# A change to a kernel

A Trainium2 kernel in raw Bass. Each change is traced through the code before it is run; then its result is given, and at the end why.

## The inputs

From the reference program:

~~~python
D_MODEL = 1024
BATCH = 1
SEQ = 512
DEPTH = 2
HEAD_DIM = 64
N_Q_HEADS = 8
N_KV_HEADS = 2
ATTN_WIDTH = N_Q_HEADS * HEAD_DIM
KV_WIDTH = N_KV_HEADS * HEAD_DIM
LRU_HEADS = 4
LRU_WIDTH = LRU_HEADS * HEAD_DIM
CONV_GROUPS = 4
CONV_WIDTH = CONV_GROUPS * HEAD_DIM
MIX_WIDTH = ATTN_WIDTH + LRU_WIDTH + CONV_WIDTH
IN_SPLITS = (ATTN_WIDTH, KV_WIDTH, KV_WIDTH, LRU_WIDTH, LRU_WIDTH, CONV_WIDTH, CONV_WIDTH, CONV_WIDTH)
IN_PROJ_WIDTH = sum(IN_SPLITS)
WINDOW = 128
BLOCK = 128
LRU_CONV_K = 4
SHORT_CONV_K = 3
LRU_C = 8.0
D_FF = ((8 * D_MODEL // 3 + 127) // 128) * 128
N_SUBLAYERS = 3
N_MOD = 3 * N_SUBLAYERS
EPS = 1e-6
NEG_INF = -1e30
GRID_W = 64
CTX_LEN = 256
N_MIXERS = 4
QBLOCK = 128
ROPE_BASE = 10000.0
LN_EPS = 1e-5
RMS_EPS = 1e-6
NEG_INF_2 = -1e30
DEEPNORM_ALPHA = (2.0 * DEPTH) ** 0.25
DEEPNORM_BETA = (8.0 * DEPTH) ** -0.25
MLA_HEADS = 16
MLA_NOPE_DIM = 64
MLA_ROPE_DIM = 32
MLA_V_DIM = 64
MLA_Q_LORA = 384
MLA_KV_LORA = 256
NA_HEADS = 16
NA_ROWS = 8
def setup_inputs(seed=0):
    out = dict(first_inputs(seed))
    for name, value in second_inputs(seed + 1).items():
        if name != "x":
            out[name + "_2"] = value
    return out
def setup_inputs(seed=0):
    import zlib
    import numpy as np
    out = dict(_drawn_inputs(seed))
    spreads = {}
    factors = {'attn_sinks': 2.971,
     'lru_gate_a_b': 8.0,
     'lru_gate_x_b': 8.0,
     'g_final': 2.831,
     'ctx_2': 5.454,
     'ada_b_2': 8.0,
     'ffn_conv_b_2': 37.583,
     'mla_q_norm_2': 8.0,
     'mla_kv_norm_2': 8.0,
     'mla_w_qb_2': 4.497,
     'na_rpb_2': 64.0}
    for name, (base, spread) in spreads.items():
        noise = np.random.default_rng([zlib.crc32(name.encode()), seed]).standard_normal(out[name].shape)
        drawn = base * np.exp(spread * noise) if base else spread * noise
        out[name] = jnp.asarray(drawn.astype(out[name].dtype))
    for name, factor in factors.items():
        out[name] = (out[name] * factor).astype(out[name].dtype)
    return out
~~~

## The kernel

This version passes the check below. Parts that the changes do not touch are left out, as marked.

~~~python
import numpy as np
import concourse.bass as bass
from concourse import mybir
F32 = mybir.dt.float32
F32R = mybir.dt.float32r
ACT = mybir.ActivationFunctionType
ALU = mybir.AluOpType
AX_X = mybir.AxisListType.X
ds = bass.ds
P = 128
D = 1024
S = 512
C = 256
KD = D // P
# ... lines 15 to 17 left out
HALVES = ((0, 12), (12, FC - 12))
# ... lines 19 to 25 left out
NQ, HD = 8, 64
# ... lines 27 to 30 left out
T = C + S
# ... lines 32 to 35 left out
GRID, NA_ROWS, NA_COLS, QC, KC_ = 64, 8, 16, 16, 32
ROWS = S // GRID
WIDE = QC + KC_
BAND = [min(max(j * QC - NA_COLS // 2, 0), GRID - KC_) for j in range(GRID // QC)]
# ... lines 40 to 47 left out
class Chain:
    def __init__(self, eng, sem):
        self.eng, self.sem, self.n = eng, sem, 0
# ... lines 51 to 58 left out
    def loop(self, count, per, body, unroll=0):
        for i in range(unroll):
            body(i, i == count - 1)
        if unroll == count:
            return
        start = self.n - unroll * per
        if count > unroll + 1:
            with self.eng.Fori(unroll, count - 1) as i:
                self.n = start + i * per
                body(i, False)
        self.n = start + (count - 1) * per
        body(count - 1, True)
        assert self.n == start + count * per, (self.n - start - (count - 1) * per, per)
# ... lines 72 to 99 left out
def gu_step(w, half, norm_first, gemv, conv=None, N=S, ctx=False):
    k0, n = HALVES[half]
    wp = weight_panels(w)
    return dict(kind="gu", iters=n // 2, shapes=[(KD, 2 * P)] * 2, n=n, wait_h=norm_first, gemv=gemv, conv=conv, k0=k0, N=N, ctx=ctx,
# ... lines 104 to 113 left out
def dn_step(w, half, gate, gemv, N=S, ctx=False, sums=None):
    k0, nk = HALVES[half]
    wp = weight_panels(w)
    return dict(kind="dn", iters=KD // 2, shapes=[(nk, P)] * 2, nk=nk, gate=gate, gemv=gemv, N=N, ctx=ctx, sums=sums,
                dma=lambda i, j: [(None, wp[:, k0:k0 + nk, ds(j * P + i * (2 * P), P)])],
                totals=dict(down0=KD // 2, down1=KD // 2, **(squares_before_tail(1) if sums == "square" else SUMS[sums])))
def proj_step(dma, gate, gemvs=(), ctx_gate=None, sums=None, order=tuple(range(KD))):
    return dict(kind="proj", iters=2, shapes=[(KD, 2 * P)] * 2, gate=gate, gemvs=list(gemvs), ctx_gate=ctx_gate, sums=sums, order=order, N=S, ctx=False,
                dma=dma, totals=dict(proj0=2, proj1=2, **(squares_before_tail(2) if sums == "square" else SUMS[sums])))
# ... lines 123 to 168 left out
    return dict(kind="mla_in", iters=1, shapes=[(KD, hi - lo) for lo, hi in spans] + [(KD, P)],
                dma=dma,
                totals=dict(low_out=4, low_sq=5, low_sum=2, low_dev=2, low_full=5, low_hi=5, low_lo=5,
                            pe_rot=1, pe_key=1, rope_in=48))
# ... lines 173 to 183 left out
    return dict(kind="mla", iters=n, shapes=[(3, PER * DQ), (2, PER * P)], dma=dma,
                totals=dict(fill_made=11 * n, fill_out=11 * n, q_rot=n,
                            s_made=pairs * n, s_max=units * n, s_exp=units * n, s_shared=units * n,
                            turned0=units * n, turned1=units * n, copied0=units * n, copied1=units * n,
                            s_weighted=pairs * n, s_kept=PER * n))
# ... lines 189 to 194 left out
        kind, n = NA_PANELS[j]
# ... lines 196 to 199 left out
    return dict(kind="na", iters=1, shapes=[(KD, 2 * P)] * len(NA_PANELS), dma=dma,
                totals=dict(fill_made=na_made(32), fill_out=33, bias_in0=PER // 2 * n * 16 * ROWS, bias_in1=PER // 2 * n * 16 * ROWS,
                            bias_made=2 * NA_ALL, na_mask=16, band_in=n * 16 * 4 * ROWS, s_biased=NA_ALL,
                            s_made=NA_ALL, s_max=NA_ALL, s_exp=NA_ALL, turned0=NA_ALL, turned1=NA_ALL,
                            copied0=NA_ALL, copied1=NA_ALL, s_weighted=NA_ALL, s_shared=NA_ALL, s_kept=KD, h_hi=KD, h_ready=KD))
# ... lines 205 to 219 left out
    kind, n = part[0], part[1]
# ... lines 221 to 228 left out
        tot.update(deviation=1)
    if mode == "ln_x":
        tot.update(centred=KD)
# ... lines 232 to 236 left out
        tot.update(x_new=KD)
    if mode in ("rms_h", "mod_h") or then:
        tot.update(h_full=KD, h_hi=KD, h_ready=KD)
    return dict(kind="norm", mode=mode, A=A, B=B, N=N, ctx=ctx, dst=dst, then=then, fused=fused, totals=tot)
# ... lines 241 to 244 left out
        tot.update(half_used=1, half_added=1, squared=2 * n, square_summed=2)
    if g is not None:
        tot.update(x_new=KD)
    return dict(kind="rms", then=then, tail=tail, mods=mods, g=g, totals=tot)
# ... lines 249 to 252 left out
        tot.update(ctx_used=1)
    return dict(kind="ln", tail=tail, A=A, B=B, then=then, totals=tot)
def mods_step(need, lo, hi, plus=(), half=()):
    return dict(kind="mods", need=need, spans=[(lo, hi, lo)] if isinstance(lo, int) else lo, plus=plus, half=half, totals={})
# ... lines 257 to 265 left out
        before = steps[-1] if l else None
# ... lines 267 to 300 left out
    return dict(kind="mixer", iters=1, shapes=[(KD, 2 * P)] * 8, dma=dma, l=l, gemvs=list(gemvs), w=a["w_in"][l],
                totals=dict(in_evac=8, lconv=2, gates_mm=2, gates_r=2, gates_i=2, lru_t=1, lru_m=1, lru_q=1, lru_h=1,
                            gelu=1, y_lru=1, y_sc=1, lam_in=1, lam_exp=1, at_s_read=8, at_s=8, at_max=8, at_exp=8, at_p=8, at_t0=8, at_t1=8, at_pt0=8, at_pt1=8,
                            at_o=8, y_at=4, h_hi=8, h_ready=8, misc_in=160))
# ... lines 305 to 313 left out
def build(nc, a, out, upto=99, probe=False):
# ... lines 315 to 322 left out
    PLAN = plan_block1(a, col)
    PLAN = (PLAN + plan_block2(a, col, PLAN[-1]))[:upto]
    PLAN.append(dict(kind="store", probe=probe, totals=dict(o_tr=4, o_out=4)))
    n_panels, n_gemvs, raw_count = 0, 0, [0, 0]
    for st in PLAN:
        st["shapes"] = st.get("shapes", [])
        st["iters"] = st.get("iters", 0)
        st["p0"] = n_panels
        st["raw0"] = tuple(raw_count)
        st["n_dma"] = [len(st["dma"](0, j)) for j in range(len(st["shapes"]))]
        for j, n in enumerate(st["n_dma"]):
            raw_count[j % 2] += 16 * n * st["iters"]
        n_panels += len(st["shapes"]) * st["iters"]
# ... lines 336 to 339 left out
        n_gemvs += len(st.get("gemvs", ())) + (st["iters"] if st.get("gemv") is not None else 0)
    streams = [st for st in PLAN if st["shapes"]]
    for st, following in zip(streams, streams[1:] + [None]):
        st["following"] = following
    for before, st in zip(PLAN, PLAN[1:]):
        st["pre"] = before if before["kind"] in ("rms", "ln") else None
    totals = Counts()
    for st in PLAN:
# ... lines 348 to 365 left out
    raw = sb("raw", [P, 2, 2048])
    w_hi = sb("w_hi", [P, 2, 2048], F32R)
    w_lo = sb("w_lo", [P, 2, 2048], F32R)
# ... lines 369 to 372 left out
    hid_hi = sb("hid_hi", [P, 12 * S], F32R)
# ... lines 374 to 376 left out
    prod_t = sb("prod_t", [P, 2, S])
# ... lines 378 to 449 left out
    nk = sb("nk", [P, 2, T], at=g_raw_at + 4096)
# ... lines 451 to 463 left out
    ps_g, ps_u, ps_d = ps_all[:, 0:2, :], ps_all[:, 2:4, :], ps_all[:, 4:6, :]
    scaled = ps_all[:, 2:4, 0:HT]
    stats = ps_all[:, 7, :], ps_all[:, 5, :]
    dev_col, r_col, gs_col, ga_col = rstd[:, 0:4], rstd[:, 4:8], rstd[:, 8:8 + KD], rstd[:, 8 + KD:8 + 2 * KD]
    bs_col, gb_col = rstd[:, 40:40 + KD], rstd[:, 48:48 + KD]
    ln_stats = ps_all[:, 5, :], ps_all[:, 7, :]
# ... lines 470 to 476 stand in the diff
    def half(k, h):
        return slice(k * S + h * HT, k * S + (h + 1) * HT)
    def tail_name(t):
        return {"dn": "down", "proj": "proj"}[t["kind"]]
    def tail_bank(t, k, h):
        bank = (5, 4)[h] if t["kind"] == "dn" else (2, 4)[h] + k - (KD - 2)
# ... lines 483 to 487 left out
    def w_view(t, slot, shape):
        nk, n = shape
        return t[:, slot, 0:nk * n].rearrange("p (k n) -> p k n", n=n)
    def ahead(st, i, j, last):
        per = len(st["shapes"])
        if j + 2 < per:
            return st, i, j + 2
        if not last:
            return st, i + 1, j + 2 - per
        f = st["following"]
# ... lines 498 to 503 stand in the diff
        return st["raw0"][j % 2] + i * per + upto
    block_cm = nc.Block()
    block = block_cm.__enter__()
    @block.sync
    def _(sp):
        def load_panel(st, i, j):
            parts = st["dma"](i, j)
            if not (st["p0"] == 0 and isinstance(i, int) and i == 0 and j < 2):
                sp.wait_ge(sem["w_split_lo"], number(st, i, j) - 1)
            for where, ap in parts:
                dst = w_view(raw, j % 2, st["shapes"][j])
# ... lines 515 to 518 left out
                sp.dma_start(dst, ap).then_inc(sem[f"raw_in{j % 2}"], 16)
        def gemv_ap(g, i=0):
# ... lines 521 to 526 left out
            return weight_panels(w[l])[:, :, ds(off + i * GP, GP)]
# ... lines 528 to 535 left out
        def load_biases():
            sp.wait_ge(sem["table_zero"], 1)
            for t in range(2):
                sp.dma_start(table[:, t, 16:47], a["na_rpb_2"][0].rearrange("h m n -> (h m) n")[t * 120:(t + 1) * 120, :]).then_inc(sem["table_in"], 16)
        def spread_biases():
            sp.wait_ge(sem["table_in"], 32)
            for t in range(2):
                for q in range(QC):
                    sp.dma_start(wide[q, t * 120 * WIDE:(t + 1) * 120 * WIDE].rearrange("(m n) -> m n", n=WIDE), table[:, t, 15 - q:15 - q + WIDE]).then_inc(sem["wide_in"], 16)
        early = None
        for st in PLAN:
# ... lines 547 to 556 left out
            elif st["kind"] == "mixer":
# ... lines 558 to 563 left out
                for m, name in enumerate(("lru_gate_a_w", "lru_gate_x_w")):
                    for h in range(4):
                        q = HD * (h % 2)
                        sp.wait_ge(sem["consts"], 5)
# ... lines 568 to 584 left out
            elif st["kind"] == "na":
# ... lines 586 to 593 left out
                def bands(i):
                    sp.wait_ge(sem["fill_out"], b["fill_out"] + (8 * i + 4 if i else 3))
                    for j in range(4):
                        for row in range(ROWS):
                            p0, q0 = (row % 4) * KC_, (row % 2) * GRID + BAND[j]
                            sp.dma_start(nvb[i % 2][p0:p0 + KC_, j, row // 4, :], nv[i % 2][q0:q0 + KC_, 2 + row // 2, :]).then_inc(sem["band_in"], 16)
# ... lines 600 to 602 left out
                sp.wait_ge(sem["wide_in"], 16 * 2 * QC)
# ... lines 604 to 619 left out
            elif st["shapes"] and st["kind"] in ("gu", "dn", "proj", "mla"):
                def one(i, g, loaded=False):
                    for j in range(0 if loaded else len(st["shapes"])):
# ... lines 623 to 633 left out
                if st["kind"] == "proj":
                    one(0, None, st is early)
                    one(1, None)
                    continue
                start = 0
                if st["p0"] == 0:
                    one(0, st.get("gemv"), True)
                    start = 1
                with sp.Fori(start, st["iters"]) as i:
                    one(i, st.get("gemv"))
                if st["p0"] == 0:
# ... lines 645 to 649 left out
        b = PLAN[-1]["base"]
        for t in range(4):
            sp.wait_ge(sem["o_out"], b["o_out"] + t + 1)
            sp.dma_start(out[0].rearrange("(t p) n -> p t n", p=P)[:, t, :], x_out[:, t, :]).then_inc(sem["stored"], 16)
        sp.wait_ge(sem["stored"], 64)
        sp.wait_ge(sem["wide_in"], 16 * 2 * QC)
    @block.gpsimd
    def _(pool):
        pool.memset(mean_m[:, :], 1.0 / D).then_inc(sem["consts"], 1)
        pool.memset(ones[:, :], 1.0).then_inc(sem["consts"], 1)
        pool.memset(eps[:, 0:1], EPS_RMS).then_inc(sem["consts"], 1)
        pool.memset(eps[:, 1:2], EPS_LN).then_inc(sem["consts"], 1)
        pool.memset(gate_w[:, :, :, :], 0.0).then_inc(sem["consts"], 1)
        pool.memset(table[:, :, :], 0.0).then_inc(sem["table_zero"], 1)
        def split_lo(target):
# ... lines 665 to 670 stand in the diff
        def h_low(b, n, k, N, full, to):
            hi, lo = to
            pool.wait_ge(sem["h_hi"], b["h_hi"] + n + 1)
            nc.gpsimd.tensor_tensor(lo[:, k * N:(k + 1) * N], full, hi[:, k * N:(k + 1) * N].bitcast(F32),
                                    ALU.subtract).then_inc(sem["h_ready"], 1)
        split_lo((streams[0], 0, 0))
        split_lo((streams[0], 0, 1))
        for st in PLAN:
# ... lines 679 to 684 left out
            elif st["kind"] == "mixer":
                for j in range(6):
                    split_lo(ahead(st, 0, j, True))
                order = [(4, lt[:, 0, :]), (5, lt[:, 1, :]), (6, sxt[:, 0, :]), (7, sxt[:, 1, :])] + [(i, mq[:, i, :]) for i in range(4)]
                for j in (6, 7):
                    split_lo(ahead(st, 0, j, True))
# ... lines 691 to 698 left out
            elif st["kind"] == "mla_in":
                for j in range(4):
                    split_lo(ahead(st, 0, j, True))
                for k in range(5):
                    pool.wait_ge(sem["low_hi"], b["low_hi"] + k + 1)
                    nc.gpsimd.tensor_tensor(low_lo[:, k, :], low[:, k, :], low_hi[:, k, :].bitcast(F32), ALU.subtract).then_inc(sem["low_lo"], 1)
            elif st["kind"] == "na":
# ... lines 706 to 720 left out
                for j in range(2):
                    split_lo(ahead(st, 0, j, True))
                for u in range(NA_ALL):
                    if u + 2 < NA_ALL:
                        made(u + 2)
                    for part in na_fill(u) or ():
                        if na_ends(part):
                            split_lo(ahead(st, 0, na_panel(part), True))
# ... lines 729 to 731 left out
            elif st["kind"] in ("gu", "dn", "proj", "mla"):
                inner = st.get("inner")
                context = st["kind"] == "dn" and inner and inner["ctx"]
                def one(i, last):
                    for j in range(len(st["shapes"])):
                        split_lo(ahead(st, i, j, last))
# ... lines 738 to 740 left out
                Chain(pool, sem["pool_chain"]).loop(st["iters"], 0, one, unroll=st["iters"] if context else 0)
    def rms_act(st, b, act, split_hi_part):
# ... lines 743 to 754 left out
        def high(n):
            h, k = n // KD, n % KD
            act.wait_ge(sem["h_full"], b["h_full"] + n + 1)
            c0 = st["then"][1] + k
            nc.scalar.activation(h_hi[:, half(k, h)], scaled[:, n % 2, :], ACT.Identity, bias=modc[:, c0:c0 + 1]).then_inc(sem["h_hi"], 1)
        act.wait_ge(sem["consts"], 5)
# ... lines 761 to 766 left out
        follow = tail and ahead(tail, tail["iters"] - 1, 1, True)
        for n in range(2 * KD):
            high(n)
# ... lines 770 to 773 left out
            if tail and n in (3, 6):
                split_hi_part(follow, n // 6)
    def ln_act(st, b, act, split_hi):
# ... lines 777 to 785 left out
        def high(n):
            h, k = n // KD, n % KD
            act.wait_ge(sem["h_full"], b["h_full"] + n + 1)
            nc.scalar.activation(h_hi[:, half(k, h)], scaled[:, n % 2, :], ACT.Identity, bias=bs_col[:, k:k + 1]).then_inc(sem["h_hi"], 1)
# ... lines 790 to 794 left out
        split_hi(ahead(tail, 1, 1, True))
        deviation(0)
        for n in range(2 * KD):
            high(n)
# ... lines 799 to 805 left out
    def mixer_act(st, b, act, split_hi):
        l = st["l"]
        dest = [lx[:, :, :], lg[:, :, :], sct[:, :, :], sxt[:, :, :], sbt[:, :, :], None, mq[:, 0:2, :], mq[:, 2:4, :]]
        def evac(j):
            act.wait_ge(sem["panel_used"], st["p0"] + j + 1)
# ... lines 811 to 816 left out
            split_hi(ahead(st, 0, j, True))
# ... lines 818 to 840 left out
        ins.then_inc(sem["act_chain"], 1)
# ... lines 842 to 846 left out
        def high(n, k, full):
            nc.scalar.activation(h_hi[:, k * S:(k + 1) * S], full, ACT.Copy).then_inc(sem["h_hi"], 1)
# ... lines 849 to 881 left out
    def mla_in_act(st, b, act, split_hi):
# ... lines 883 to 897 left out
        for j in range(3):
            act.wait_ge(sem["panel_used"], st["p0"] + j + 1)
# ... lines 900 to 905 left out
        act.wait_ge(sem["panel_used"], st["p0"] + 4)
# ... lines 907 to 915 left out
        nc.scalar.activation(kr[:, 0:C], low_pe[:, 0:C], ACT.Copy).then_inc(sem["act_chain"], 1)
# ... lines 917 to 926 left out
    def mla_act(st, b, act, split_hi):
        def fill_out(i, name, bank):
            if name is None or name == "rotated":
                return
            if name == "k_odd":
                act.wait_ge(sem["panel_used"], st["p0"] + 2 * i + 2)
# ... lines 933 to 987 left out
        for u in range(U):
# ... lines 989 to 998 left out
            if n in (2, 3):
                split_hi(ahead(st, i, n - 2, i == PASSES - 1))
        keep(U - 1)
    def na_act(st, b, act, split_hi):
        permuted = dict(j=GRID // QC, q=QC)
        def fill_out(f, bank):
# ... lines 1005 to 1007 left out
            if na_ends(parts[-1]):
                act.wait_ge(sem["panel_used"], st["p0"] + na_panel(parts[-1]) + 1)
# ... lines 1010 to 1015 left out
            else:
                for m, part in enumerate(parts):
                    part_ps, c = ps[:, m * C:(m + 1) * C], part[1] % 2
                    if part[0] == "q":
                        ins = nc.scalar.activation(nq[:, c, :].rearrange("p (j r q) -> p r j q", **permuted), ps.rearrange("p (r j q) -> p r j q", **permuted),
                                                   ACT.Copy, scale=HD ** -0.5)
                    elif part[0] == "k":
                        ins = nc.scalar.activation(nk[:, c, C:T], ps, ACT.Copy)
                    elif part[0] == "kc":
                        ins = nc.scalar.activation(nk[:, c, 0:C], part_ps, ACT.Copy)
                    else:
                        ins = nc.scalar.activation(nv[c][:, part[2], :], part_ps, ACT.Copy)
# ... lines 1028 to 1046 left out
        def high(k):
            act.wait_ge(sem["s_kept"], b["s_kept"] + k + 1)
            nc.scalar.activation(h_hi[:, k * S:(k + 1) * S], on_lat[:, k, :], ACT.Copy).then_inc(sem["h_hi"], 1)
        for f, bank in enumerate(NA_BANKS):
            if f == 4:
                split_hi(ahead(st, 0, 0, True))
            fill_out(f, bank)
        split_hi(ahead(st, 0, 1, True))
        exps(0)
        fill_out(NA_FIRST, 7)
        for u in range(NA_ALL):
# ... lines 1058 to 1063 left out
            for part in na_fill(u) or ():
                if na_ends(part):
                    split_hi(ahead(st, 0, na_panel(part), True))
            if u >= 25:
                high(u - 25)
        keep(NA_ALL - 1)
        high(KD - 1)
# ... lines 1071 to 1080 stand in the diff
            nc.scalar.activation(w_view(w_hi, j % 2, st["shapes"][j]), w_view(raw, j % 2, st["shapes"][j]),
                                 ACT.Copy).then_inc(sem["w_split_hi"], 1)
        def split_hi_part(target, part):
            st, i, j = target
            k0, k1 = part * (KD // 2), (part + 1) * (KD // 2)
            if part == 0:
                act.wait_ge(sem[f"raw_in{j % 2}"], raw_need(st, i, j))
                act.wait_ge(sem["panel_used"], number(st, i, j) - 1)
            ins = nc.scalar.activation(w_view(w_hi, j % 2, st["shapes"][j])[:, k0:k1, :], w_view(raw, j % 2, st["shapes"][j])[:, k0:k1, :], ACT.Copy)
            if part:
                ins.then_inc(sem["w_split_hi"], 1)
# ... lines 1092 to 1096 left out
        def norm_deviation(st):
            b, N = st["base"], st["N"]
            act.wait_ge(sem["square_summed"], b["square_summed"] + 1)
            nc.scalar.activation(rstd[:, 0:N], ps_s[:, 0:N], ACT.Sqrt, bias=eps[:, 1:2]).then_inc(sem["deviation"], 1)
# ... lines 1101 to 1104 left out
        for st in PLAN:
# ... lines 1106 to 1108 left out
            if st["kind"] == "load":
# ... lines 1110 to 1121 left out
                split_hi((streams[0], 0, 0))
                split_hi((streams[0], 0, 1))
# ... lines 1124 to 1127 left out
            elif st["kind"] == "norm":
                buf, N = src(st)
                if st["mode"] != "mod_h":
# ... lines 1131 to 1144 left out
                    act.wait_ge(sem["consts"], 5)
# ... lines 1146 to 1149 left out
                        nc.scalar.activation(dst_of(st)[0][:, k * N:(k + 1) * N], full_t[:, k % 2, 0:N], ACT.Copy).then_inc(sem["h_hi"], 1)
            elif st["kind"] == "rms":
                rms_act(st, b, act, split_hi_part)
            elif st["kind"] == "ln":
                ln_act(st, b, act, split_hi)
            elif st["kind"] == "gu":
# ... lines 1156 to 1165 stand in the diff
                        nc.scalar.activation(gate_t[:, :, 0:N], ps_g[:, :, 0:N], ACT.Silu).then_inc(sem["g_read"], 1)
                        split_hi(ahead(st, i, 1, last))
                    else:
                        wc, bc = st["conv"]
                        for c in range(2):
                            cc = st["k0"] + i * 2 + c
                            ins = nc.scalar.activation(gate_t[:, c, 0:N], ps_g[:, c, 0:N], ACT.Identity,
                                                       scale=colv[:, ds(wc + 2 * FC + st["k0"] + FC + c + i * 2, 1)], bias=colv[:, ds(bc + FC + st["k0"] + c + i * 2, 1)])
                        ins.then_inc(sem["g_affine"], 1)
                        act.wait_ge(sem["g_conv"], b["g_conv"] + i + 1)
                        nc.scalar.activation(gate_t[:, :, 0:N], gate_t[:, :, 0:N], ACT.Silu).then_inc(sem["g_read"], 1)
                        split_hi(ahead(st, i, 1, last))
                        act.wait_ge(sem["panel_used"], p0 + i * 2 + 2)
                        act.wait_ge(sem["hid_lo"], hl + i)
                        for c in range(2):
# ... lines 1181 to 1194 stand in the diff
                inner = st.get("inner")
                def one(i, last):
                    for j in range(len(st["shapes"])):
                        if st["sums"] in ("square", "ln") and last and j == 1:
                            break
                        split_hi(ahead(st, i, j, last))
                        if st["sums"] == "square":
# ... lines 1202 to 1204 left out
                            for c in range(per):
                                w = ds(i * (2 * per * N) + (j * per + c) * N, N)
                                nc.scalar.activation(squares.rearrange("p k n -> p (k n)")[:, w], v[:, w], ACT.Square).then_inc(sem["squared"], 1)
                    if inner and inner["ctx"]:
                        if i == 0:
                            norm_deviation(inner)
# ... lines 1211 to 1220 left out
                ch.loop(st["iters"], 0, one, unroll=st["iters"] if inner else 0)
            elif st["kind"] == "mixer":
                mixer_act(st, b, act, split_hi)
            elif st["kind"] == "mla_in":
                mla_in_act(st, b, act, split_hi)
            elif st["kind"] == "mla":
                mla_act(st, b, act, split_hi)
            elif st["kind"] == "na":
                na_act(st, b, act, split_hi)
# ... lines 1230 to 1232 left out
                    nc.scalar.activation(h_hi[:, k * S:(k + 1) * S], (o_lat if st["ctx"] else on_lat)[:, k, :], ACT.Copy).then_inc(sem["h_hi"], 1)
# ... lines 1234 to 1240 left out
    def mixer_pe(st, b, pe, reduce_gemv, triple, first_panel):
        for j in range(8):
            pair = (ps_g, ps_u)[j % 2]
            pe.wait_ge(sem["w_split_lo"], st["p0"] + j + 1)
            if j >= 2:
                pe.wait_ge(sem["in_evac"], b["in_evac"] + j - 1)
            whi, wlo = (w_view(t, j % 2, st["shapes"][j]) for t in (w_hi, w_lo))
            if j == 0:
                first_panel(st, [pair[:, c, :] for c in range(2)]).then_inc(sem["panel_used"], 1)
# ... lines 1250 to 1263 left out
            ins.then_inc(sem["panel_used"], 1)
# ... lines 1265 to 1278 left out
        def scores(h):
            i, g = h // 2, h % 2
            pr = slice(g * HD, (g + 1) * HD)
# ... lines 1282 to 1284 left out
            for n in range(4):
                q = mq[pr, i, n * P:(n + 1) * P]
                o = pair[:, n // 2, (n % 2) * 2 * P:(n % 2 + 1) * 2 * P]
                if n == 0:
                    ins = nc.tensor.matmul(o[:, P:2 * P], q, mk[pr, 0:P], start=True, stop=True)
                else:
                    ins = nc.tensor.matmul(o, q, mk[pr, (n - 1) * P:(n + 1) * P], start=True, stop=True)
# ... lines 1292 to 1328 left out
    def mla_in_pe(st, b, pe, triple, first_panel, sum_half, spread_half):
# ... lines 1330 to 1338 left out
        for j in range(4):
            pe.wait_ge(sem["w_split_lo"], st["p0"] + j + 1)
            if j >= 2:
                pe.wait_ge(sem["low_out"], b["low_out"] + j - 1)
            whi, wlo = (w_view(t, j % 2, st["shapes"][j]) for t in (w_hi, w_lo))
            if j == 0:
# ... lines 1345 to 1354 left out
                first_panel(st, [bank for bank, c0, c1, c in plans[j]]).then_inc(sem["panel_used"], 1)
# ... lines 1356 to 1366 left out
            ins.then_inc(sem["panel_used"], 1)
# ... lines 1368 to 1373 left out
    def mla_pe(st, b, pe, triple):
        lows = lambda k, s: [t[:, k, s] for t in (low_hi, low_lo)]
        lat, ctx_s = slice(C, T), slice(0, C)
        p0 = st["p0"]
        def chunk(o, j, cc, s):
            whi, wlo = (w_view(t, j, st["shapes"][j]) for t in (w_hi, w_lo))
            at, nk = ((0, 3), (3, 2))[j]
# ... lines 1381 to 1390 left out
        def fill(i, name, bank):
# ... lines 1392 to 1395 left out
            if name == "q_rope":
                pe.wait_ge(sem["w_split_lo"], p0 + 2 * i + 1)
# ... lines 1398 to 1406 left out
            elif name in ("k_even", "k_odd"):
                if name == "k_even":
                    pe.wait_ge(sem["w_split_lo"], p0 + 2 * i + 2)
# ... lines 1410 to 1412 left out
            elif name == "ctx_odd":
                chunk(ps[:, 0:C], 0, cols(1), ctx_s).then_inc(sem["panel_used"], 1)
# ... lines 1415 to 1419 left out
            ins.then_inc(sem["panel_used" if name == "k_odd" else "fill_made"], 1)
# ... lines 1421 to 1511 left out
    def na_pe(st, b, pe, triple, sum_squares):
        p0 = st["p0"]
        def fill(f, bank):
# ... lines 1515 to 1517 left out
            for m, part in enumerate(parts):
                panel = na_panel(part)
                pe.wait_ge(sem["w_split_lo"], p0 + panel + 1)
# ... lines 1521 to 1536 left out
                if na_ends(part):
                    ins.then_inc(sem["panel_used"], 1)
# ... lines 1539 to 1607 left out
    def _(pe):
        def reduce_gemv(g, i=0, slot=0):
            pe.wait_ge(sem["gemv_done"], g + i + 1)
            for h in range(2):
                part = lambda t: accs[slot][:, t, h * P:(h + 1) * P]
# ... lines 1613 to 1618 left out
        def sums_of(st, b, i, name, last=False):
# ... lines 1620 to 1666 left out
        def rms_pe(st):
# ... lines 1668 to 1673 left out
            pe.wait_ge(sem["w_split_lo"], last + 1)
# ... lines 1675 to 1678 left out
            dn = tail["kind"] == "dn"
# ... lines 1680 to 1682 left out
            for h in range(2):
# ... lines 1684 to 1698 left out
                ins.then_inc(sem["panel_used" if h else "half_used"], 1)
        def ln_pe(st):
            b, tail = st["base"], st["tail"]
            last = tail["p0"] + 3
            gemvs = half_of(tail["gemvs"], 1)
            mean_of = lambda k, h: nc.tensor.matmul(ps_s[:, h * HT:(h + 1) * HT], mean_m[:, :], x[:, half(k, h)], start=(k == 0), stop=(k == KD - 1))
            pe.wait_ge(sem["w_split_lo"], last + 1)
# ... lines 1706 to 1709 left out
            whi, wlo = (w_view(t, 1, tail["shapes"][1]) for t in (w_hi, w_lo))
            for h in range(2):
# ... lines 1712 to 1735 left out
                ins.then_inc(sem["panel_used" if h else "half_used"], 1)
# ... lines 1737 to 1758 left out
        def first_panel(st, banks, j=0):
            pre = st["pre"]
            nb = pre["base"]
            whi, wlo = (w_view(t, j, st["shapes"][j]) for t in (w_hi, w_lo))
# ... lines 1763 to 1790 left out
        pe.wait_ge(sem["consts"], 5)
        for st in PLAN:
# ... lines 1793 to 1822 left out
            elif kind == "context":
                pe.wait_ge(sem["c_rows_in"], 16)
                pe.wait_ge(sem["product"], b["product"])
# ... lines 1826 to 1839 left out
                    sum_means(st)
                if st["mode"] == "ln_x":
                    pe.wait_ge(sem["centred"], b["centred"] + KD)
                if "squared" in st["totals"]:
                    sum_squares(st)
            elif kind == "gu":
                N, p0 = st["N"], st["p0"]
# ... lines 1847 to 1853 stand in the diff
                        pe.wait_ge(sem[read], b[read] + i)
                        whi, wlo = (w_view(t, j, st["shapes"][j]) for t in (w_hi, w_lo))
                        if st["pre"] and isinstance(i, int) and i == 0 and j == 0:
                            first_panel(st, [bank[:, c, :] for c in range(2)]).then_inc(sem["panel_used"], 1)
                            continue
# ... lines 1859 to 1864 stand in the diff
                                ins = triple(bank[:, c, 0:N], whi[:, k, cc], wlo[:, k, cc], *m, k == 0, k == KD - 1)
                        ins.then_inc(sem["panel_used"], 1)
                        if inner and j == 0 and isinstance(i, int) and i == 0:
                            pe.wait_ge(sem["centred"], inner["base"]["centred"] + KD)
                            sum_squares(inner)
                    if st["gemv"] is not None:
                        reduce_gemv(st["gemv"], i)
                if st["pre"]:
                    one(0, False)
                    with pe.Fori(1, st["iters"]) as i:
                        one(i, False)
                else:
                    Chain(pe, None).loop(st["iters"], 0, one, unroll=1 if inner else 0)
            elif kind == "dn":
                N, p0, nk = st["N"], st["p0"], st["nk"]
# ... lines 1880 to 1891 stand in the diff
                        if st["sums"] == "square" and last:
                            break
                    if st["gemv"] is not None:
                        reduce_gemv(st["gemv"], i)
                    if inner and inner["ctx"] and i == 0:
                        pe.wait_ge(sem["centred"], inner["base"]["centred"] + KD)
# ... lines 1898 to 1900 left out
                if st["sums"] is None or st["sums"] == "square":
                    Chain(pe, None).loop(st["iters"], 0, one, unroll=st["iters"] if inner and inner["ctx"] else 0)
                else:
                    one(0, False)
                    one(1, False)
                    sums_of(st, b, 0, "down")
                    with pe.Fori(2, st["iters"]) as i:
                        one(i, False)
                        sums_of(st, b, i - 1, "down")
                    sums_of(st, b, st["iters"] - 1, "down", True)
            elif kind == "proj":
                p0 = st["p0"]
                def one(i, gemvs):
                    for j, bank in enumerate((ps_g, ps_u)):
                        pe.wait_ge(sem["w_split_lo"], p0 + i * 2 + j + 1)
                        pe.wait_ge(sem[f"proj{j}"], b[f"proj{j}"] + i)
                        whi, wlo = (w_view(t, j, st["shapes"][j]) for t in (w_hi, w_lo))
# ... lines 1918 to 1938 left out
                        ins.then_inc(sem["panel_used"], 1)
# ... lines 1940 to 1945 left out
                for i in range(2):
                    one(i, half_of(st["gemvs"], i))
# ... lines 1948 to 1955 left out
            elif kind == "store":
                for n in ("down0", "down1", "x_new", "x_in", "proj0", "proj1", "h_ready", "s_kept", "low_lo"):
                    if b[n] and not (n == "x_new" and n in PLAN[-2]["totals"]):
                        pe.wait_ge(sem[n], b[n])
                for k in range(KD):
                    if "x_new" in PLAN[-2]["totals"]:
# ... lines 1962 to 1980 left out
    def rms_dve(st, b, dve, ch):
# ... lines 1982 to 1984 left out
        def add_half(h):
# ... lines 1986 to 1988 left out
            else:
                dve.wait_ge(sem["panel_used"], tail["p0"] + 2 * tail["iters"])
# ... lines 1991 to 2007 left out
        def low_part(n):
            h, k = n // KD, n % KD
            dve.wait_ge(sem["h_hi"], b["h_hi"] + n + 1)
            V.scalar_tensor_tensor(h_lo[:, half(k, h)], scaled[:, n % 2, :], modc[:, shift + k:shift + k + 1], h_hi[:, half(k, h)].bitcast(F32),
                                   ALU.add, ALU.subtract).then_inc(sem["h_ready"], 1)
# ... lines 2013 to 2040 left out
    def ln_dve(st, b, dve, ch):
# ... lines 2042 to 2045 left out
        def add_half(h):
            if h == 0:
                dve.wait_ge(sem["half_used"], b["half_used"] + 1)
            else:
                dve.wait_ge(sem["panel_used"], tail["p0"] + 4)
# ... lines 2051 to 2055 left out
        def centre(n):
# ... lines 2057 to 2061 left out
            V.tensor_tensor(v, v, ps_s[:, h * HT:(h + 1) * HT], ALU.subtract).then_inc(sem["centred"], 1)
# ... lines 2063 to 2073 left out
        def low_part(n):
            h, k = n // KD, n % KD
            dve.wait_ge(sem["h_hi"], b["h_hi"] + n + 1)
            V.scalar_tensor_tensor(h_lo[:, half(k, h)], scaled[:, n % 2, :], bs_col[:, k:k + 1], h_hi[:, half(k, h)].bitcast(F32),
                                   ALU.add, ALU.subtract).then_inc(sem["h_ready"], 1)
# ... lines 2079 to 2119 left out
        ins = nc.vector.tensor_tensor(squares[:, 0, :], squares[:, 0, :], squares[:, k, :], ALU.add)
# ... lines 2121 to 2124 left out
    def mixer_dve(st, b, dve, ch, mix_gemv):
# ... lines 2126 to 2180 left out
        def soften(h):
# ... lines 2182 to 2190 left out
            for n in (2, 3):
                last = V.scalar_tensor_tensor(att[:, q, n, :], pair[:, 1, (n - 2) * 2 * P:(n - 1) * 2 * P], HD ** -0.5, alibi[:, head, :], ALU.mult, ALU.add)
# ... lines 2193 to 2230 left out
    def conv_taps(st, b, i, dve, ch):
        N, p0 = st["N"], st["p0"]
# ... lines 2233 to 2354 left out
    def _(dve):
        ch = Chain(dve, sem["dve_chain"])
        def gemv(g, slot=0, i=0, count=None, ahead=0):
            dve.wait_ge(sem[f"gemv_in{slot}"], count)
            if not (isinstance(i, int) and g + i - ahead <= 0):
                dve.wait_ge(sem["gemv_reduced"], g + i - ahead)
# ... lines 2361 to 2379 left out
        def centre(st):
            b, (buf, N) = st["base"], src(st)
            dve.wait_ge(sem["mean_summed"], b["mean_summed"] + (0 if st["fused"] else 1))
            for k in range(KD):
                v = buf[:, k * N:(k + 1) * N]
                nc.vector.tensor_tensor(v, v, ps_s[:, 0:N], ALU.subtract).then_inc(sem["centred"], 1)
# ... lines 2386 to 2399 left out
        def inner_low(st, k):
            b, N = st["base"], st["N"]
            dve.wait_ge(sem["h_hi"], b["h_hi"] + k + 1)
            nc.vector.tensor_tensor(h_lo[:, k * N:(k + 1) * N], full_t[:, k % 2, 0:N], h_hi[:, k * N:(k + 1) * N].bitcast(F32),
                                    ALU.subtract).then_inc(sem["h_ready"], 1)
        n_gemv = [0, 0]
        for st in PLAN:
# ... lines 2407 to 2410 left out
            if kind == "load":
                dve.wait_ge(sem["c_act"], 1)
                dve.wait_ge(sem["consts"], 5)
# ... lines 2414 to 2423 left out
            elif kind == "norm":
# ... lines 2425 to 2429 left out
                if mode == "ln_x":
                    dve.wait_ge(sem["mean_summed"], b["mean_summed"] + (0 if st["fused"] else 1))
                    for k in range(KD):
                        v = buf[:, k * N:(k + 1) * N]
                        nc.vector.tensor_tensor(v, v, ps_s[:, 0:N], ALU.subtract).then_inc(sem["centred"], 1)
# ... lines 2435 to 2457 left out
            elif kind == "gu":
                N, p0, hh = st["N"], st["p0"], b["hid_hi"]
                per_g = 0 if st["gemv"] is None else (15 if st["gemv"] >= G_ADA else 8)
                start0 = n_gemv[0]
                def one(i, last):
# ... lines 2463 to 2467 left out
                    dve.wait_ge(sem["panel_used"], p0 + i * 2 + 2)
                    dve.wait_ge(sem["hid_hi"], hh + i)
                    other = ps_u[:, :, 0:N] if st["conv"] is None else prod_t[:, :, 0:N]
                    nc.vector.tensor_tensor(prod_t[:, :, 0:N], gate_t[:, :, 0:N], other, ALU.mult).then_inc(sem["product"], 1)
                    dve.wait_ge(sem["hid_hi"], hh + i + 1)
                    w = ds(i * (2 * N), 2 * N)
                    nc.vector.tensor_tensor(hid_lo[:, w].rearrange("p (c n) -> p c n", c=2), prod_t[:, :, 0:N],
                                            hid_hi[:, w].rearrange("p (c n) -> p c n", c=2).bitcast(F32), ALU.subtract).then_inc(sem["hid_lo"], 1)
# ... lines 2476 to 2480 left out
            elif kind == "dn":
                N, p0 = st["N"], st["p0"]
# ... lines 2483 to 2488 left out
                def one(i, last):
                    if per_g:
                        gemv(st["gemv"], 0, i, start0 + 16 + i * 16)
                    for j in range(2):
                        dve.wait_ge(sem["panel_used"], p0 + i * 2 + j + 1)
                        v = buf[:, ds(i * (2 * N) + j * N, N)]
                        nc.vector.scalar_tensor_tensor(v, ps_d[:, j, 0:N], modc[:, ds(st["gate"] + j + i * 2, 1)], v, ALU.mult, ALU.add).then_inc(sem[f"down{j}"], 1)
# ... lines 2496 to 2525 left out
                for j in range(2):
                    dve.wait_ge(sem[f"down{j}"], b[f"down{j}"] + st["iters"] - (1 if st["sums"] == "square" and j else 0))
            elif kind == "proj":
                p0 = st["p0"]
                def one(i, last):
                    gemvs = half_of(st["gemvs"], i)
                    for j, bank in enumerate((ps_g, ps_u)):
# ... lines 2533 to 2538 left out
                        dve.wait_ge(sem["panel_used"], p0 + i * 2 + j + 1)
# ... lines 2540 to 2552 left out
                for j in range(2):
                    dve.wait_ge(sem[f"proj{j}"], b[f"proj{j}"] + st["iters"] - (1 if st["sums"] in ("square", "ln") and j else 0))
# ... lines 2555 to 2616 left out
~~~

## The check

Each version is built for the chip and then run in the instruction-level simulator with its race detector on. The run must end, and the outputs must be finite and agree with the reference within bounds. A version can fail by a data race, a semaphore race, a deadlock, NaN or inf, wrong values, a read of memory that it has not written, or a refusal by the build. The simulator fills memory that was never written with NaN and refuses most reads of bytes that still belong to an earlier tile.

## Change 1, to the kernel above

~~~diff
--- before.py
+++ after.py
@@ -470,7 +470,8 @@
     ps_mod, ps_s = ps_all[:, 6, :], ps_all[:, 7, :]
     names = sorted(set(totals.at) | {"raw_in0", "raw_in1", "w_split_hi", "w_split_lo", "panel_used",
                                      "gemv_in0", "gemv_in1", "gemv_done", "gemv_reduced", "rows_in", "const_in", "x_rows_in", "c_rows_in",
-                                     "consts", "act_chain", "dve_chain", "pool_chain", "stored", "table_in", "table_zero", "wide_in"})
+                                     "consts", "act_chain", "dve_chain", "pool_chain", "stored", "table_in", "table_zero", "wide_in",
+                                     "part_used", "w_part_hi", "w_part_lo"})
     sem = {n: nc.alloc_semaphore(n) for n in names}
     def src(st):
         return (hc, C) if st["ctx"] else (x, S)
@@ -498,6 +499,12 @@
         return (f, 0, j + 2 - per) if f is not None else None
     def number(st, i, j):
         return st["p0"] + i * len(st["shapes"]) + j
+    ctx_first = next(st["p0"] for st in PLAN if st["kind"] == "gu" and st["ctx"])
+    def in_parts(st):
+        return st["kind"] in ("gu", "dn") and st["ctx"]
+    def part_view(t, st, j, part):
+        nk = st["shapes"][j][0] // 2
+        return w_view(t, j % 2, st["shapes"][j])[:, part * nk:(part + 1) * nk, :]
     def raw_need(st, i, j):
         per = 16 * sum(st["n_dma"][j % 2::2])
         upto = 16 * sum(st["n_dma"][j % 2:j + 1:2])
@@ -665,6 +672,12 @@
             if target is None:
                 return
             st, i, j = target
+            if in_parts(st):
+                pool.wait_ge(sem["w_part_hi"], number(st, i, j) + 1 - ctx_first)
+                nc.gpsimd.tensor_tensor(part_view(w_lo, st, j, 0), part_view(raw, st, j, 0), part_view(w_hi, st, j, 0).bitcast(F32), ALU.subtract).then_inc(sem["w_part_lo"], 1)
+                pool.wait_ge(sem["w_split_hi"], number(st, i, j) + 1)
+                nc.gpsimd.tensor_tensor(part_view(w_lo, st, j, 1), part_view(raw, st, j, 1), part_view(w_hi, st, j, 1).bitcast(F32), ALU.subtract).then_inc(sem["w_split_lo"], 1)
+                return
             pool.wait_ge(sem["w_split_hi"], number(st, i, j) + 1)
             v = lambda t: w_view(t, j % 2, st["shapes"][j])
             nc.gpsimd.tensor_tensor(v(w_lo), v(raw), v(w_hi).bitcast(F32), ALU.subtract).then_inc(sem["w_split_lo"], 1)
@@ -1071,10 +1084,27 @@
     @block.scalar
     def _(act):
         ch = Chain(act, sem["act_chain"])
+        def split_first(target):
+            st, i, j = target
+            n = number(st, i, j)
+            act.wait_ge(sem[f"raw_in{j % 2}"], raw_need(st, i, j))
+            if isinstance(n, int) and n < ctx_first + 2:
+                act.wait_ge(sem["panel_used"], n - 1)
+            else:
+                act.wait_ge(sem["part_used"], n - 1 - ctx_first)
+            nc.scalar.activation(part_view(w_hi, st, j, 0), part_view(raw, st, j, 0), ACT.Copy).then_inc(sem["w_part_hi"], 1)
+        def split_second(target):
+            st, i, j = target
+            act.wait_ge(sem["panel_used"], number(st, i, j) - 1)
+            nc.scalar.activation(part_view(w_hi, st, j, 1), part_view(raw, st, j, 1), ACT.Copy).then_inc(sem["w_split_hi"], 1)
         def split_hi(target):
             if target is None:
                 return
             st, i, j = target
+            if in_parts(st):
+                split_first(target)
+                split_second(target)
+                return
             act.wait_ge(sem[f"raw_in{j % 2}"], raw_need(st, i, j))
             if not (st["p0"] == 0 and isinstance(i, int) and i == 0 and j < 2):
                 act.wait_ge(sem["panel_used"], number(st, i, j) - 1)
@@ -1156,10 +1186,21 @@
                 N = st["N"]
                 p0, pr, hl = st["p0"], b["product"], b["hid_lo"]
                 inner = st.get("inner")
+                def high(i):
+                    act.wait_ge(sem["product"], pr + i + 1)
+                    nc.scalar.activation(hid_hi[:, ds(i * (2 * N), 2 * N)].rearrange("p (c n) -> p c n", c=2), prod_t[:, :, 0:N],
+                                         ACT.Copy).then_inc(sem["hid_hi"], 1)
                 def one(i, last):
-                    split_hi(ahead(st, i, 0, last))
-                    if inner and isinstance(i, int) and i == 0:
-                        norm_deviation(inner)
+                    follow = ahead(st, i, 0, last)
+                    if st["ctx"]:
+                        split_first(follow)
+                        if inner and isinstance(i, int) and i == 0:
+                            norm_deviation(inner)
+                        if not (isinstance(i, int) and i == 0):
+                            high(i - 1)
+                        split_second(follow)
+                    else:
+                        split_hi(follow)
                     act.wait_ge(sem["panel_used"], p0 + i * 2 + 1)
                     act.wait_ge(sem["product"], pr + i)
                     if st["conv"] is None:
@@ -1181,14 +1222,15 @@
                             ins = nc.scalar.activation(prod_t[:, c, 0:N], ps_u[:, c, 0:N], ACT.Identity,
                                                        scale=colv[:, ds(wc + 2 * FC + st["k0"] + c + i * 2, 1)], bias=colv[:, ds(bc + st["k0"] + c + i * 2, 1)])
                         ins.then_inc(sem["u_affine"], 1)
-                    act.wait_ge(sem["product"], pr + i + 1)
-                    nc.scalar.activation(hid_hi[:, ds(i * (2 * N), 2 * N)].rearrange("p (c n) -> p c n", c=2), prod_t[:, :, 0:N],
-                                         ACT.Copy).then_inc(sem["hid_hi"], 1)
+                    if not st["ctx"]:
+                        high(i)
                 if inner:
                     act.wait_ge(sem["h_ready"], inner["base"]["h_ready"])
                     for k in range(KD):
                         norm_squares(inner, k)
-                ch.loop(st["iters"], 0, one, unroll=1 if inner else 0)
+                ch.loop(st["iters"], 0, one, unroll=1 if st["ctx"] else 0)
+                if st["ctx"]:
+                    high(st["iters"] - 1)
             elif st["kind"] in ("dn", "proj"):
                 N, name, per = st["N"], {"dn": "down", "proj": "proj"}[st["kind"]], KD // 2 // st["iters"]
                 v = src(st)[0]
@@ -1847,7 +1889,10 @@
                 inner = st.get("inner")
                 def one(i, last):
                     for j, bank in enumerate((ps_g, ps_u)):
-                        pe.wait_ge(sem["w_split_lo"], p0 + i * 2 + j + 1)
+                        if st["ctx"]:
+                            pe.wait_ge(sem["w_part_lo"], p0 + i * 2 + j + 1 - ctx_first)
+                        else:
+                            pe.wait_ge(sem["w_split_lo"], p0 + i * 2 + j + 1)
                         if st is streams[2] and j == 1:
                             pe.wait_ge(sem["hc_in"], KD)
                         read = ("g_read", "product")[j]
@@ -1859,6 +1904,9 @@
                         for k in range(KD):
                             if st["wait_h"] and j == 0 and not st["pre"]:
                                 pe.wait_ge(sem["h_ready"], b["h_ready"] - KD + k + 1)
+                            if st["ctx"] and k == KD // 2:
+                                ins.then_inc(sem["part_used"], 1)
+                                pe.wait_ge(sem["w_split_lo"], p0 + i * 2 + j + 1)
                             m = [t[:, k * N:(k + 1) * N] for t in ((c1_hi, c1_lo) if st["ctx"] else (h_hi, h_lo))]
                             for c in range(2):
                                 cc = slice(c * P, (c + 1) * P)
@@ -1880,12 +1928,18 @@
                 inner = st.get("inner")
                 def one(i, last):
                     for j in range(2):
-                        pe.wait_ge(sem["w_split_lo"], p0 + i * 2 + j + 1)
+                        if st["ctx"]:
+                            pe.wait_ge(sem["w_part_lo"], p0 + i * 2 + j + 1 - ctx_first)
+                        else:
+                            pe.wait_ge(sem["w_split_lo"], p0 + i * 2 + j + 1)
                         pe.wait_ge(sem[f"down{j}"], b[f"down{j}"] + i)
                         whi, wlo = (w_view(t, j, st["shapes"][j]) for t in (w_hi, w_lo))
                         for k in range(nk):
                             if j == 0 and k % 2 == 0:
                                 pe.wait_ge(sem["hid_lo"], b["hid_lo"] - (nk - k) // 2 + 1)
+                            if st["ctx"] and k == nk // 2:
+                                ins.then_inc(sem["part_used"], 1)
+                                pe.wait_ge(sem["w_split_lo"], p0 + i * 2 + j + 1)
                             m = [t[:, k * N:(k + 1) * N] for t in (hid_hi, hid_lo)]
                             ins = triple(ps_d[:, j, 0:N], whi[:, k, :], wlo[:, k, :], *m, k == 0, k == nk - 1)
                         ins.then_inc(sem["panel_used"], 1)
~~~

### Trace

1. Hunks in order.
- Names: adds semaphores `part_used`, `w_part_hi` and `w_part_lo`.
- Helpers: `ctx_first` is the first context `gu` panel, `in_parts` selects context `gu`/`dn`, and `part_view` is the first or second half of the k rows of a slot of `raw`, `w_hi` or `w_lo`.
- Pool `split_lo`: two subtractions per context panel, incrementing `w_part_lo` then `w_split_lo`.
- Scalar `split_first`/`split_second`: halves of the `w_hi` copy, waiting on `part_used` and `panel_used`.
- Scalar `gu`: `high` is moved one trip later for context, the first split is spread around it, and `norm_deviation` moves under `ctx`.
- Scalar `gu` tail: unroll depends on `ctx`, with a final `high(iters - 1)`.
- PE `gu`: waits `w_part_lo`, then at k = 4 increments `part_used` and waits `w_split_lo`.
- PE `dn`: the same at k = `nk // 2`.

2. Counting of the new semaphores. For panel n, Pool waits `w_part_hi >= n + 1 - ctx_first`; at n = `ctx_first` that is 1, met by that panel's own first half. PE waits `w_part_lo >= p0 + i * 2 + j + 1 - ctx_first`, also 1 there. `part_used` for a target n must reach n - 1 - `ctx_first`; at n = `ctx_first` + 2 that is 1, the first half of panel n - 2. These sums need the context panels to be contiguous in panel number. The plan's lines are left out, so a second context group cannot be excluded or shown. Within one group the counts agree.

3. Does the delayed `high` close a cycle? `HALVES[0]` has 12 chunks, so `iters` is 6: trip 0 is unrolled, 1 to 4 are in the loop, 5 is last. Trip 0: `split_first` targets local panel 2, which needs panel 0's first half; there is no `high`; `split_second` needs panel 0 whole. PE panel 0 needs only weights, earlier reads and `h_ready` counts of an earlier step. Trip 3: `split_first` for panel 8 needs the first half of panel 6, and PE panel 6 waits `g_read` at base + 3, given by trips 0 to 2. `high(2)` waits `product` at pr + 3. The vector engine's product 2 needs panels through 5 and `hid_hi` at hh + 2, given by `high(1)` in trip 2. Panel 7 waits `product` at base + 3, the same increment. Each wait points backwards, so there is no cycle here.

4. `prod_t` and `gate_t` under the delay. Product i waits `hid_hi` at `hh + i`, so `high(i - 1)` has read `prod_t` first. The Silu on `gate_t` still follows `act.wait_ge(sem["product"], pr + i)`, so product i - 1 has been read. In trip 5 the target is a `dn` panel, and `high(5)` comes after both next-step splits. The second of those needs all 12 `gu` panels used, which PE reaches without `high(5)`. PE in `dn` then waits `hid_lo` before its moving operand reads. That order holds.

5. In `gu`, `norm_deviation(inner)` now runs only if `st["ctx"]`. Would a non-context `gu` with an `inner` lose it? The assignment of `inner` is in left-out lines; nothing printed shows such a step.

6. Reuse of bytes within equal shapes. A `gu` panel is (8, 256), 2048 elements per slot, and part 0 is elements 0 to 1023. PE increments `part_used` on the last matmul of k = 3, so elements 0 to 1023 of `w_hi` and `w_lo` have been read. `part_view` and `k == KD // 2` cut at the same element. For `dn` after `dn`, with 12 rows of 128, the cut is at 768 on both sides. Both close. The first two context panels use the whole `panel_used`, which covers the earlier non-context shapes.

7. Reuse across a shape change, `gu` to `dn`. The target part 0 is 0 to 767 (or 0 to 639 for ten rows), and the outgoing panel has released 0 to 1023. It is inside the released range, so the write is covered.

8. Reuse across `dn` to `gu`. `hid_hi` is indexed from zero in every half: `ds(i * (2 * N), 2 * N)` for writing and `k * N` for reading. So the first half's `dn` must consume it before the second half's `gu` refills it, and the context order is gu 0, dn 0, gu 1, dn 1. Call the first `dn` panel d. It has 4 trips and panels d to d + 7; gu 1 begins at d + 8.

At trip 3, j = 0, `ahead` gives panel d + 8 in slot 0. `split_first` waits `raw_in0` and then `part_used >= d + 7 - ctx_first`, since n is far from `ctx_first + 2`. That count is reached by panel d + 6 at `k == nk // 2`, k = 6, attached to the matmul of k = 5. PE has then read `w_hi` elements 0 to 767. The incoming write is `part_view(w_hi, st, 0, 0)` with shape (8, 256): four rows, elements 0 to 1023. Elements 768 to 1023 are rows k = 6 and 7 of panel d + 6, not yet read.

9. Does another wait cover those 256 elements (1 KiB per partition)? ScalarE's previous split targets d + 7, and its `split_second` waits `panel_used >= d + 6`, which is panels through d + 5 only. Panel d + 6 would need `panel_used >= d + 7`, and that wait stands in `split_second` of d + 8, after the overlapping write. The raw load waits `w_split_lo >= d + 7`, which shows that d + 6 was split, not that it was multiplied. PE's own wait at k = 6 is `w_split_lo >= d + 7`, which the Pool work on d + 6 meets; it does not order PE against ScalarE's new copy. No edge exists.

10. Pool repeats it in `w_lo`: after `w_part_hi` for d + 8 it writes elements 0 to 1023 of slot 0, while PE may still read rows 6 and 7 of d + 6. The next target, d + 9 in slot 1, has the same gap against d + 7 unless the square-sum branch breaks off that split. The Trainium skill's architecture overview says engines run in parallel and are ordered only through semaphores, so nothing implicit holds the write back.

11. Remaining places. `ins` exists at both boundaries, since k is 4, 5 or 6 there. With ten rows, `hid_lo` is still waited at even k and the boundary is k = 5, so they do not interfere. `first_panel` skips `part_used`, but it serves `h_hi` steps after `rms`/`ln`, and context reads `c1_hi`. The Pool operands are SBUF only, and the ScalarE copies are SBUF to SBUF, so both are legal.

12. Weighing. The unordered write of `w_hi` elements 768 to 1023 at the `dn` to `gu` boundary follows from the printed waits and shapes, and it is a missing edge on every schedule. A deadlock from non-contiguous context panels is possible only through unseen plan lines. Wrong values could follow from the overwrite, but the race detector would meet the unordered pair first. The forecast is a data race on `w_hi` (and then `w_lo`) between ScalarE and PE.

Verdict before the run: it fails with a data race (chance of passing: 6 in 100).

### Result

The version failed with a data race.

~~~text
RaceCondition: Single-core race (core 0)
WRITE(w_hi_54) without proper synchronization with prior op READ(w_hi_54) which is PE instruction #15298, but this WRITE is only synchronized with PE instructions through #15296.
Prior Instruction I-19400 :  PE Matmult out=[dt.float32@ps_all_set+2048:[[4096, 128], [1, 256]]] in=[dt.float32r@hid_lo_59_set+1536:[[6144, 128], [1, 256]], dt.float32r@w_hi_54_set+768:[[4096, 128], [1, 128]]] start_tensor_calc=False stop_tensor_calc=False tile_size=(128, 128) tile_position=(0, 0) 
Current Instruction I-5913 : ACT Activation wait:S[part_used]>=19 out=[dt.float32r@w_hi_54_set:[[4096, 128], [1, 1024]]] in=[dt.float32@raw_53_set:[[4096, 128], [1, 1024]], 0, 1, 0] func=ActivationFunctionType.Copy  update:S[w_part_hi]++1
~~~

## Trying a fix

Steps 8 and 9 found this. `part_used >= 19` is panel `ctx_first + 20`, the second context `gu` after 12 + 8 panels; its ACT write covers elements 0 to 1023. PE's read at `w_hi` +768 is row 6. Both opening `gu` panels need the `panel_used` wait before `split_first`.

~~~diff
--- before.py
+++ after.py
@@ -1089,5 +1089,5 @@
             n = number(st, i, j)
             act.wait_ge(sem[f"raw_in{j % 2}"], raw_need(st, i, j))
-            if isinstance(n, int) and n < ctx_first + 2:
+            if st["kind"] == "gu" and isinstance(i, int) and i == 0:
                 act.wait_ge(sem["panel_used"], n - 1)
             else:
~~~

Slots 0 and 1 of a new context `gu` now wait for the whole outgoing panel before the first copy; Pool inherits that order through `w_part_hi`. The same wait already stood in `split_second` right after, so no cycle is added, and no count changes. The old `ctx_first + 2` case is included. The risk left is a later context group that breaks the counts, or an `inner` on a `gu` without context, both in left-out lines. Chance of passing: 84 in 100.

The patched version passed the check.

The run confirms that the race is gone and that no second fault showed in this check; the patched version was not run on a chip. The patch cures the fault. It gives up the half-panel overlap on the two opening panels of each context `gu` after the first, which already waited for `panel_used` there, and keeps it elsewhere. Another place for a fix is PE's `dn` release: after eight rows, 8 * 128 = 1024 elements would be free; this was not run.

## Why change 1 failed

The rule that decides comes from code and message: a write by one engine must be ordered, directly or through other waits, after every earlier read by another engine of the bytes that it replaces. Before the change, `act.wait_ge(sem["panel_used"], number(st, i, j) - 1)` stood ahead of the whole copy, so the panel shapes did not matter.

A chip could be harmed: the skill's architecture page says engines run in parallel and synchronize only through semaphores, so rows 6 and 7 could be multiplied with another panel's weights (not run).

The trace in hindsight. The verdict before the run was right. Steps 8 and 9 decided it: the first found the bytes that were not yet released, the second ruled out the other waits.

Step 2 left panel contiguity open, and step 8 inferred the order gu 0, dn 0, gu 1 while the plan's lines are left out. The run's message fits both. Step 5 rested on the unseen assignment of `inner`; the patched version leaves that code alone and passes. The `w_lo` overlap and the `d + 9` gap in step 10 are named by no message, and the patched version's wait covers both through `w_part_hi` and `i == 0`. Step 12 names ScalarE and PE for `w_lo` too; the writer there is Pool, as step 10 says.

To carry over. When a buffer is released in parts, compare in elements what the outgoing panel's part frees with what the incoming panel's part writes, at every change of panel shape in both directions and at each repetition, not only at the first entry.
